# A change to a kernel

A Trainium2 kernel in raw Bass. Each change is traced through the code before it is run; then its result is given, and at the end why.

## The inputs

From the reference program:

~~~python
D_MODEL = 1024
BATCH = 1
SEQ = 256
DEPTH = 2
DA_HEADS = 4
DA_HEAD_DIM = 64
DA_WIDTH = DA_HEADS * 2 * DA_HEAD_DIM
CONV_CH = 512
CONV_WIDTH = 31
SB_HEADS = 8
SB_HEAD_DIM = 64
SB_WIDTH = SB_HEADS * SB_HEAD_DIM
N_BRANCH = 3
Q_BLOCK = 128
ROPE_THETA = 10000.0
MAX_POS_OFFSET = 1024
EPS = 1e-6
NEG_INF = -1e30
IN_SIZES = (DA_WIDTH, DA_WIDTH, DA_WIDTH, 2 * CONV_CH, SB_WIDTH, SB_WIDTH, SB_WIDTH, N_BRANCH * D_MODEL)
IN_COLS = sum(IN_SIZES)
IN_SPLITS = tuple(int(v) for v in np.cumsum(IN_SIZES)[:-1])
N_EXPERTS = 64
TOP_K = 8
N_GROUPS = 8
TOPK_GROUPS = 4
EXPERT_FF = 256
SHARED_FF = 256
ROUTED_SCALE = 2.5
EXPERT_BLOCK = 128
CTX_LEN = 256
GRID_W = 64
N_EVEN = (DEPTH + 1) // 2
N_ODD = DEPTH // 2
M_HEADS = 4
M_HEAD_DIM = D_MODEL // M_HEADS
M_WIDTH = M_HEADS * M_HEAD_DIM
M_CHUNK = 128
M_CONV = 3
P_WINDOWS = (2, 4, 8, 16)
P_GROUPS = len(P_WINDOWS)
P_GROUP_DIM = D_MODEL // P_GROUPS
P_WIDTH = P_GROUPS * P_GROUP_DIM
AB_WIDTH = M_WIDTH + P_WIDTH
def setup_inputs(seed=0):
    out = dict(first_inputs(seed))
    for name, value in second_inputs(seed + 1).items():
        if name != "x":
            out[name + "_2"] = value
    return out
def setup_inputs(seed=0):
    import zlib
    import numpy as np
    out = dict(_drawn_inputs(seed))
    spreads = {}
    factors = {'norm_mix_g': 4.078,
     'qn_g': 5.141,
     'kn_g': 6.735,
     'lam_q1': 4.167,
     'lam_k1': 6.063,
     'subln_g': 4.576,
     'b_dw': 5.315,
     'conv_ln_g': 6.273,
     'conv_ln_b': 8.0,
     'b_proj_b': 5.381,
     'g_pre_2': 3.778,
     'g_post_2': 7.163,
     'ab_mnorm_2': 22.421,
     'ab_pool_scale_2': 8.0,
     'c_sink_2': 64.0,
     'lam_q2': 2.858}
    for name, (base, spread) in spreads.items():
        noise = np.random.default_rng([zlib.crc32(name.encode()), seed]).standard_normal(out[name].shape)
        drawn = base * np.exp(spread * noise) if base else spread * noise
        out[name] = __import__('jax').numpy.asarray(drawn.astype(out[name].dtype))
    for name, factor in factors.items():
        out[name] = (out[name] * factor).astype(out[name].dtype)
    return out
~~~

## The kernel

This version passes the check below. Parts that the changes do not touch are left out, as marked.

~~~python
import math
from contextlib import ExitStack
import numpy as np
import concourse.bass as bass
from concourse import mybir
F32 = mybir.dt.float32
I32 = mybir.dt.int32
U32 = mybir.dt.uint32
ALU = mybir.AluOpType
ACT = mybir.ActivationFunctionType
AX = mybir.AxisListType.X
P = 128
D = 1024
# ... lines 14 to 25 left out
LN_EXP = "natural_log_exp_and_others"
# ... lines 27 to 32 left out
PAUSE = "pause"
CONST_COLS = {}
def make_consts():
    p = np.arange(P)
    cols = []
# ... lines 38 to 63 left out
    before = np.where(p[:, None] < p[None, :], 0.0, NEG)
# ... lines 65 to 93 left out
class Signal:
    def __init__(self, sem, name, table, ps):
        self.sem, self.name, self.table, self.ps, self.n = sem, name, table, ps, 0
    def __call__(self, *key, ps=None):
        self.n += 1
        if key:
            assert key not in self.table, key
            self.table[key] = (self.sem, self.n)
            if ps is not None:
                self.ps[key] = ps
        return self.sem, 1
    def also(self, *key):
        assert key not in self.table, key
        self.table[key] = (self.sem, self.n)
    def all(self):
        return self.sem, self.n
class Kit:
    def __init__(self, nc, ctx, I, consts, out):
        self.nc, self.ctx, self.I, self.consts, self.out = nc, ctx, I, consts, out
        self.te, self.ac, self.ve, self.gp, self.sp = nc.tensor, nc.scalar, nc.vector, nc.gpsimd, nc.sync
        self.ev, self.ps = {}, {}
        self.pe = Signal(self.sem("matmul_done"), "pe", self.ev, self.ps)
        self.act = Signal(self.sem("act_done"), "act", self.ev, self.ps)
        self.dve = Signal(self.sem("dve_done"), "dve", self.ev, self.ps)
        self.pool = Signal(self.sem("pool_done"), "pool", self.ev, self.ps)
# ... lines 119 to 125 stand in the diff
        self.until = [() for _ in range(8)]
        self.rot, self.turn, self.te_seen = list(range(8)), 0, {}
        self.items, self.flat = [], {}
    def sem(self, name):
        return self.ctx.enter_context(self.nc.semaphore(name))
    def sb(self, name, shape):
        return self.ctx.enter_context(self.nc.sbuf_tensor(name, shape, F32))
    def bank(self, *until, only=None):
        if only is None:
            only = self.rot[self.turn % len(self.rot)]
            self.turn += 1
        for key in self.until[only]:
            sem, value = yield key
            if self.te_seen.get(sem.name, 0) < value:
                self.te.wait_ge(sem, value)
                self.te_seen[sem.name] = value
        self.until[only] = until
        return self.banks[only]
# ... lines 144 to 149 left out
        if self.over or (self.need is not None and self.need not in K.ev):
# ... lines 151 to 157 left out
def run(K, programs, lasting=()):
# ... lines 159 to 177 left out
    for _ in range(n):
        yield PAUSE
def meet(K, eng, own, name, wait=True):
    K.ev[("end", name, own.name)] = own.all()
    if wait:
        for other in ("pe", "act", "dve", "pool"):
            sem, value = yield ("end", name, other)
            if value > 0 and not (other == "pe" and own.name == "pe"):
                eng.wait_ge(sem, value)
def products(te, o, pairs, first=True, last=True, lax=False):
    for i, (l, r) in enumerate(pairs):
        ins = te.matmul(o, l, r, start=(first and i == 0), stop=(last and i == len(pairs) - 1), skip_group_check=lax)
    return ins
class Arena:
    def __init__(self, K, at=0):
        self.K, self.at = K, at
# ... lines 194 to 203 left out
def memory(K):
    nc, ctx = K.nc, K.ctx
    K.cst = K.sb("cst", [P, K.consts.shape[1]])
    K.ring_t = K.sb("ring", [P, UNITS * UNIT])
    K.xT = K.sb("xT", [P, 8, 512])
    K.hT = K.sb("hT", [P, 4096])
    K.par = K.sb("par", [P, 928])
    K.ar = K.sb("ar", [P, AR_COLS])
    K.banks = [ctx.enter_context(nc.psum_tensor(f"ps{i}", [P, 512], F32)) for i in range(8)]
    K.wdw = [K.sb(f"wdw{l}", [P, 124]) for l in range(LAYERS)]
    K.pmisc = K.sb("pmisc", [P, P])
    K.cosT, K.sinT = K.sb("cosT", [P, 256]), K.sb("sinT", [P, 256])
    K.landed = [K.sem(f"ring_landed{i}") for i in range(UNITS + 1)]
    K.mod_kept = [nc.dram_tensor(f"mod_kept{i}", (8, D), F32).ap() for i in range(4)]
    K.s_more = [[K.sem(f"more_landed{l}{i}") for i in range(2)] for l in range(LAYERS)]
    K.more = [[Signal(K.sem(f"more_{n}{l}"), n, K.ev, K.ps) for n in ("pe", "act", "dve")] for l in range(LAYERS)]
    K.h = K.hT[:, 0:2048].rearrange("p (k t) -> p k t", k=8)
    K.merged = K.hT[:, 2048:4096].rearrange("p (k t) -> p k t", k=8)
    K.ident, K.ones = C(K, "ident"), C(K, "ones")
    at = [0]
    def col(n):
# ... lines 225 to 228 left out
    K.craw = col(24).rearrange("p (c k) -> p c k", c=3)
    K.cact = col(24).rearrange("p (c k) -> p c k", c=3)
    K.bmod = [col(48).rearrange("p (j k) -> p j k", j=6) for _ in range(LAYERS)]
    K.bmod2 = [col(24).rearrange("p (j k) -> p j k", j=3) for _ in range(2)]
    K.gmix, K.gffn, K.gpre, K.gpost = [[col(8) for _ in range(2)] for _ in range(4)]
    K.brow = [col(64) for _ in range(LAYERS)]
    K.bgate, K.sink = col(4), col(16)
    K.mods = [col(48).rearrange("p (c j k) -> p c j k", c=1, j=6) for _ in range(LAYERS)]
    K.mods2 = [col(48).rearrange("p (c j k) -> p c j k", c=2, j=3) for _ in range(2)]
    K.neglam, K.sublnS = [[col(1) for _ in range(LAYERS)] for _ in range(2)]
    K.lams, K.lexp = col(4), col(4)
    K.amix, K.affn = [[col(8) for _ in range(LAYERS)] for _ in range(2)]
    K.sc2, K.gt2 = [[col(16).rearrange("p (s k) -> p s k", s=2) for _ in range(2)] for _ in range(2)]
    K.e_x, K.t_x = [[col(MORE) for _ in range(LAYERS)] for _ in range(2)]
    K.e_int = [col(MORE).bitcast(I32) for _ in range(LAYERS)]
    K.n_int = [col(1).bitcast(I32) for _ in range(LAYERS)]
def C(K, name):
    o, n = CONST_COLS[name]
    return K.cst[:, o:o + n]
def k_major(flat, n, k=8):
    return flat[:, 0:k * n].rearrange("p (k n) -> p k n", k=k)
def beside_x(e):
    return e % 4 == 1 and e < LAST_ASIDE
def ring_plan(K):
    I = K.I
    def cols(key, w, c0, n, units):
        src = w.rearrange("(p k) n -> p k n", k=8)[:, :, c0:c0 + n]
        K.plan(key, units, [(lambda f: k_major(f, n), src)])
# ... lines 257 to 260 left out
        src = w.rearrange("(k p) n -> p k n", k=8)[:, 4 * q:4 * q + 4, :]
        K.plan(key, 2, [(lambda f: k_major(f, D, 4), src)])
    def rows(key, w, k, units):
        src = w.rearrange("(c p) n -> p c n", c=k)
# ... lines 265 to 319 left out
    K.plan(("ctx",), 1, [(lambda f: f.rearrange("p (i d) -> p i d", i=2), I["ctx_2"][0].rearrange("(i p) d -> p i d", p=P))])
    abw = I["ab_w_in_2"][0]
    cols(("gates",), abw, 7 * D, 16, 1)
    rows(("poolw",), I["ab_pool_w_2"][0].rearrange("g c d -> (g c) d"), 8, 1)
    for g in range(4):
        cols(("pin", g), abw, 5 * D + g * 256, 256, 1)
        cols(("pgate", g), abw, 6 * D + g * 256, 256, 1)
    for h in range(4):
        for n, b in (("q", 0), ("k", 1), ("v", 2), ("o", 3), ("z", 4)):
            cols((n, h), abw, b * D + h * 256, 256, 1)
# ... lines 330 to 336 stand in the diff
    pos, live = 0, []
    K.loads = []
    for key, units, parts, place in K.items:
        if place:
            K.flat[key] = place[0]
            K.loads.append((key, place[1], [(dst(place[0]), src) for dst, src in parts]))
# ... lines 343 to 346 left out
        K.flat[key] = K.ring_t[:, pos * UNIT:(pos + units) * UNIT]
        K.loads.append((key, [("used", *x[2]) for x in under], [(dst(K.flat[key]), src) for dst, src in parts]))
        pos += units
def sp_program(K):
# ... lines 351 to 354 left out
    sp.dma_start(K.gmix[0], by_feature(K.I["norm_mix_g"][0])).then_inc(K.s_part, 16)
    counts = [0] * len(landed)
    for n, (key, under, parts) in enumerate(K.loads):
# ... lines 358 to 362 left out
        for dst, src in parts:
            sp.dma_start(dst, src).then_inc(landed[k], 16)
# ... lines 365 to 374 left out
    arena = Arena(K, 10360)
    K.rows, K.lamrow, K.posi = arena(3, P), arena(8, 64), arena(256)
    K.posf, K.ang, K.rn, K.wrap = [arena(256) for _ in range(4)]
    K.rt0 = arena(2, 1024)
    K.xin = K.hT[:, 0:2048].rearrange("p (i d) -> p i d", i=2)
    I = K.I
    K.misc, at = [], 0
    K.misc_rows = []
# ... lines 383 to 400 left out
    K.n_rows = at
    K.PM = {k: K.pmisc[:, o:o + n] for k, o, n in K.misc}
def act_params(K):
    ac, I = K.ac, K.I
    for q, v in enumerate((I["c"][0], I["c_ctx_2"], I["c_2"][0])):
        ac.dma_start(K.craw[:, q, :], by_feature(v)).then_inc(K.s_c, 16)
def by_feature(v):
    return v.rearrange("(p k) -> p k", k=8)
def pool_params(K):
    I = K.I
    K.gp.wait_ge(*(yield ("ring", "mod", 0, 1, 1)))
    def load(dst, src, slow=False):
        K.gp.dma_start(dst, src, allow_slow_non_contiguous=slow).then_inc(K.s_par, 16)
# ... lines 414 to 417 left out
    for dst, src in K.misc_rows:
# ... lines 419 to 430 left out
        for dst, n in ((K.gpre, "g_pre_2"), (K.gpost, "g_post_2")):
# ... lines 432 to 440 left out
def pe_mod_rows(K, name, l, j, col, only=None):
    te = K.te
# ... lines 443 to 456 left out
    te, rows = K.te, pe_mod_rows(K, "mod", 0, j, first_cond(K))
# ... lines 458 to 462 left out
        ins = te.matmul(b[:, 4 * k:4 * k + 4], K.rt0[:, j, k::8], K.ident[:, 0::32], start=True, stop=True)
# ... lines 464 to 489 left out
def pe_mod_later(K, l, n0, n1, bank=None):
    for name, q, j in later_parts(l)[n0:n1]:
        col = first_cond(K) if name == "mod" else (lambda kk: K.cact2[:, kk, :])
        yield from pe_mod_rows(K, name, q, j, col, only=bank)
def act_mod_later(K, l, n0, n1):
    first = len(early_parts(l))
    for n in range(n0, n1):
        yield from act_mod_row(K, l, first + n)
def pool_mods(K, l, n0, n1):
    gp, parts = K.gp, early_parts(l) + later_parts(l)
    for n in range(n0, min(n1, len(parts))):
        key = parts[n]
        r = 4 if key[0] == "mod" else 8
        kept, col = K.mod_kept[n % 4], K.mcol[n]
# ... lines 504 to 513 left out
    ve = K.ve
# ... lines 515 to 517 left out
def dve_mod_part(K, l, key):
    name, q, j = key
    col = K.mcol[(early_parts(l) + later_parts(l)).index(key)]
# ... lines 521 to 529 left out
        for k0 in (0, 4):
# ... lines 531 to 536 left out
        for k0 in (0, 4):
# ... lines 538 to 547 left out
    te = K.te
# ... lines 549 to 556 left out
    ac = K.ac
# ... lines 558 to 572 left out
    te = K.te
# ... lines 574 to 582 left out
    ac = K.ac
# ... lines 584 to 592 left out
    ve, own = K.ve, K.dve.all
# ... lines 594 to 636 left out
def act_norm_sum(K, tag, c0, n, sq, r, before, table=True):
    ac = K.ac
# ... lines 639 to 647 left out
    ac.activation(r, r, ACT.Exp, scale=-0.5).then_inc(*K.act("rstd", tag))
def act_norm_shift(K, tag, n, h, shift):
    for k in range(8):
        for s in range(n // 256):
            seg = slice(s * 256, (s + 1) * 256)
            K.ac.wait_ge(*(yield ("normed", tag, k, s)))
            K.ac.activation(h[:, k, seg], h[:, k, seg], ACT.Identity,
                            bias=shift[s][:, k:k + 1]).then_inc(*K.act("h", tag, k, s))
def act_norm(K, tag, c0, n, h, shift, sq, r, before, table=True):
    yield from act_norm_sum(K, tag, c0, n, sq, r, before, table)
    yield from act_norm_shift(K, tag, n, h, shift)
def pe_norm(K, tag, n, sq):
    b = yield from K.bank(("rstd", tag))
    for k in range(8):
        if k % 2 == 0:
            K.te.wait_ge(*(yield ("sq", tag, k)))
        ins = K.te.matmul(b[:, 0:n], K.ones, sq[:, k, :], start=(k == 0), stop=(k == 7))
    ins.then_inc(*K.pe("norm_sum", tag, ps=b))
def dve_norm(K, tag, c0, n, h, scale, r):
    ve = K.ve
    ve.wait_ge(*(yield ("rstd", tag)))
    for k in range(8):
        for s in range(n // 256):
            seg = slice(s * 256, (s + 1) * 256)
            ve.scalar_tensor_tensor(h[:, k, seg], K.xT[:, k, c0 + s * 256:c0 + (s + 1) * 256], scale[s][:, k:k + 1],
                                    r[:, seg], ALU.mult, ALU.mult).then_inc(*K.dve("normed", tag, k, s))
# ... lines 674 to 676 left out
    arena = Arena(K)
    K.sq8, K.r1 = arena(8, 256), arena(256)
    arena = Arena(K)
    K.qR, K.kR = arena(4, 256), arena(4, 256)
    K.va, K.vc = arena(2, 512), arena(2, 512)
    K.hpad, K.acc = arena(4, 286), arena(4, 256)
    K.qc, K.kc = K.merged[:, 0:4, :], K.merged[:, 4:8, :]
    keep = arena.at
    K.q_raw, K.q_sq, K.q_t1, K.q_r = [[arena(2, 256) for _ in range(2)] for _ in range(4)]
    arena = Arena(K, keep)
    K.oa, K.oc = arena(4, 256), arena(4, 256)
    K.diff = [dict(s=arena(2, 256), a=arena(256), st=arena(8), at=arena(3, P), o=arena(256)) for _ in range(2)]
    K.stick_z, K.stick_e = [[arena(384) for _ in range(2)] for _ in range(2)]
    K.lnm, K.lnr = arena(256), arena(256)
    K.rt1 = [arena(1024) for _ in range(2)]
    K.mcol = [arena(8, 8) for _ in range(6)]
    room = arena(256)
    K.mcol += [room[:, n * 64:(n + 1) * 64].rearrange("p (a b) -> p a b", a=8) for n in range(4)]
    K.cact2 = room.rearrange("p (a b) -> p a b", a=8)
    K.gate_a = K.xT[:, :, 0:256]
    K.ob = K.hpad[:, :, 0:256]
    arena = Arena(K)
    K.f_y, K.sg = [arena(256) for _ in range(3)], arena(8, 256)
# ... lines 700 to 776 left out
def act_projections(K, l):
# ... lines 778 to 803 left out
    for it in range(4):
        gain = K.PM["qn_g" if it < 2 else "kn_g", l]
# ... lines 806 to 1578 left out
def choose(K, dve, lists, x0, s):
# ... lines 1580 to 1583 left out
    for b in range(2):
# ... lines 1585 to 1587 left out
        for a, src in enumerate((posm, mk)):
# ... lines 1589 to 1592 left out
            dst = at[:, b, :] if a == 0 else K.more_tok_w[:, b, :, 1]
# ... lines 1594 to 1704 left out
def sp_more_first(K, l, n):
# ... lines 1706 to 1714 left out
    dst, name, k = ((a[:, 0, :], "w1", 8), (a[:, 1, :], "w3", 8), (b, "w2", 2))[m]
# ... lines 1716 to 1811 left out
def act_sum(K, l):
    for i in range(2):
        for q in range(2):
            K.ac.activation(K.y_s[:, i, q * 512:(q + 1) * 512], K.banks[2 * i + q][:, :],
                            ACT.Copy).then_inc(*K.act("y", l, i, q))
# ... lines 1817 to 1833 left out
def second_memory(K):
# ... lines 1835 to 1859 left out
    K.dm = [K.ym[:, 7, :].rearrange("p (j t) -> p j t", j=4),
            K.cst[:, causal:causal + 512].rearrange("p (j t) -> p j t", j=4)]
    rows, more = [arena(512) for _ in range(4)], K.cst[:, recip:recip + 768]
    K.Cd = [[(rows[0], 0), (rows[1], 0), (more[:, 0:256], 256), (more[:, 512:640], 384)],
# ... lines 1864 to 1870 stand in the diff
    K.at1 = [arena(256) for _ in range(2)]
# ... lines 1872 to 1880 stand in the diff
    for q in range(2):
        dve_scale(K, K.sc2[l][:, q, :], K.mods2[l][:, q, 1, :], K.gpre[l])
        K.ve.tensor_tensor(K.gt2[l][:, q, :], K.mods2[l][:, q, 2, :], K.gpost[l], ALU.mult).then_inc(*K.dve())
    K.dve.also("scales2", l)
    K.ve.wait_ge(*K.dve.all())
def pe_scan(K):
    te, h = K.te, K.h2
    w = K.flat["gates",][:, 0:128].rearrange("p (k n) -> p k n", k=8)
    b = yield from K.bank(("g16",))
    te.wait_ge(*(yield ("ring", "gates")))
    products(te, b[0:16, :], [(w[:, kk, :], h[:, kk, :]) for kk in range(8)]).then_inc(*K.pe("g16_ps", ps=b))
# ... lines 1892 to 1909 left out
def act_scan(K):
# ... lines 1911 to 1913 left out
    ac.activation(K.g16[0:16, :], K.ps["g16_ps",][0:16, :], ACT.Copy).then_inc(*K.act("g16"))
    yield PAUSE
    for t in range(4):
        ac.wait_ge(*(yield ("gate_rows_ps", t)))
        ac.activation(K.gates[0:4, t, :], K.ps["gate_rows_ps", t][0:4, :], ACT.Identity,
                      bias=K.bgate[0:4, t:t + 1]).then_inc(*K.act("gate_rows", t))
        yield PAUSE
    for d in range(2):
        if d == 1:
            ac.wait_ge(*(yield ("scan_turned", 0)))
        ac.wait_ge(*K.act.all())
        ac.activation(e, K.gates[0:4, 2 * d + 1, :], ACT.Abs).then_inc(*K.act())
        ac.wait_ge(*K.act.all())
        ac.activation(e, e, ACT.Exp, scale=-1.0).then_inc(*K.act())
        yield PAUSE
        ac.wait_ge(*K.act.all())
        ac.activation(e, e, ACT.Ln, bias=K.ones[0:4, 0:1]).then_inc(*K.act("log_f", d))
# ... lines 1931 to 2014 left out
def act_pools(K):
    ac = K.ac
    shift = [K.mods2[0][:, 0, 0, :], K.mods2[0][:, 1, 0, :]]
# ... lines 2018 to 2107 left out
def decayed(K, d, i, t0, t1):
    tile, first = K.Cd[d][i]
    return tile[:, t0 - first:t1 - first]
def pe_project(K, n, hd, c):
    w = k_major(K.flat[n, hd], 256)
    b = yield from K.bank(("m_conv", n, hd, c))
    if c == 0:
        K.te.wait_ge(*(yield ("ring", n, hd)))
# ... lines 2116 to 2119 left out
def pe_outer(K, hd):
    te, h = K.te, K.h2
    w = k_major(K.flat["o", hd], 256)
    te.wait_ge(*(yield ("ring", "o", hd)))
# ... lines 2124 to 2131 left out
    te.wait_ge(*(yield ("ring", "z", hd)))
    for c in range(2):
        b = yield from K.bank(("z_gate", hd, c), only=6 + c)
        for half in range(2):
            cols = slice(half * 256, half * 256 + 256)
            products(te, b[:, cols], [(w[:, kk, c * P:(c + 1) * P], h[:, kk, cols])
                                      for kk in range(8)]).then_inc(*K.pe("z_ps", hd, 2 * c + half, ps=b))
            yield PAUSE
    K.pe.also("used", "z", hd)
def pe_finish(K, hd):
    for c in range(2):
        b = yield from K.bank(("ym", hd, c))
        if c == 0:
            K.te.wait_ge(*(yield ("hs_normed", hd)))
# ... lines 2146 to 2155 stand in the diff
        if hd > 0:
            yield from pe_finish(K, hd - 1)
        for c in range(2):
            yield from pe_project(K, "k", hd, c)
        w = k_major(K.flat["v", hd], 256)
        te.wait_ge(*(yield ("ring", "v", hd)))
        for j in range(4):
            b = yield from K.bank(("v", hd, j))
            products(te, b[:, 0:256], [(h[:, kk, j * P:(j + 1) * P], w[:, kk, :])
                                       for kk in range(8)]).then_inc(*K.pe("v_ps", hd, j, ps=b))
        K.pe.also("used", "v", hd)
# ... lines 2167 to 2182 left out
        for d in range(2):
            for j in range(4):
# ... lines 2185 to 2195 left out
                products(te, b[:, 0:257], [(decayed(K, d, i, j * P, (j + 1) * P), K.vaug[:, i, :])
                                           for i in src]).then_inc(*K.pe("hs_ps", hd, d, j, ps=b))
        while (yield from step(outer)):
            pass
    yield from pe_about_pools(K)
    yield from pe_finish(K, 3)
# ... lines 2202 to 2207 stand in the diff
                ac.wait_ge(*(yield ("m_ps", n, hd, c)))
                if (n, c) == ("q", 0):
                    for key in (("upads_zero",), ("k_conv_done", hd - 1) if hd else ("upads_zero",)):
# ... lines 2211 to 2214 left out
                ac.activation(K.upad[:, :, 1:257], segments(K.ps["m_ps", n, hd, c][:, :]),
                              ACT.Copy).then_inc(*K.act("m_conv", n, hd, c))
        for j in range(4):
# ... lines 2218 to 2220 left out
            ac.activation(K.vaug[:, j, 0:256], K.ps["v_ps", hd, j][:, 0:256], ACT.Copy).then_inc(*K.act("v", hd, j))
        for d in range(2):
# ... lines 2223 to 2226 left out
            for i, rest in enumerate(taken(d)):
                bias = K.acol[:, i, d, hd:hd + 1]
                ac.activation(decayed(K, d, i, i * P, (i + 1) * P), K.dm[d][:, i, :], ACT.Exp, bias=bias).then_inc(*K.act())
                for r0, r1 in rest:
                    ac.activation(decayed(K, d, i, r0, r1), ps[:, r0:r1], ACT.Exp, bias=bias).then_inc(*K.act())
# ... lines 2232 to 2246 left out
        for j in range(4):
            ac.activation(K.oh[:, j, :], K.hs[:, j, :], ACT.Square,
                          accum_out=K.ss8[:, j:j + 1]).then_inc(*K.act("hs_sq", hd, j))
        ac.wait_ge(*(yield ("hs_inv", hd)))
        ac.activation(K.ss8[:, 4:8], K.ss8[:, 4:8], ACT.Sqrt).then_inc(*K.act("hs_rstd", hd))
def dve_finish(K, hd):
    for c in range(2):
        K.ve.wait_ge(*(yield ("hs_turned", hd, c)))
        K.ve.wait_ge(*(yield ("z_gate", hd, c)))
        K.ve.scalar_tensor_tensor(K.ym[:, 2 * hd + c, :], K.ps["hs_turned", hd, c][:, :],
                                  K.PM["mnorm"][:, 2 * hd + c:2 * hd + c + 1], K.zT[:, c, :], ALU.mult,
                                  ALU.mult).then_inc(*K.dve("ym", hd, c))
# ... lines 2259 to 2264 stand in the diff
        ve.wait_ge(*own())
        for n in ("q", "k"):
            for c in range(2):
# ... lines 2268 to 2292 left out
        for d in range(2):
            for j in range(4):
                st = K.stt[:, j, 2 * d:2 * d + 1]
                ve.wait_ge(*(yield ("den", hd, d, j)))
                ps = K.ps["hs_ps", hd, d, j]
                ve.tensor_tensor(st, st, K.ecol[:, j, d, hd:hd + 1], ALU.max).then_inc(*K.dve())
                ve.wait_ge(*own())
                ve.reciprocal(st, st).then_inc(*K.dve())
# ... lines 2301 to 2317 left out
    yield from dve_finish(K, 3)
def pool_heads(K):
    gp = K.gp
# ... lines 2321 to 2426 stand in the diff
                               for kk in range(8)]).then_inc(*K.pe("ak_ps", a, ps=b))
        yield from pe_swap(K, 7 + a)
    for j in range(4):
        b = yield from K.bank(("av", j))
        products(te, b[:, 0:256], [(h[:, kk, j * P:(j + 1) * P], w[:, kk, 256:512])
# ... lines 2432 to 2434 left out
    K.pe.also("used", "ckv")
def pe_swap(K, n):
    b = yield from K.bank(("a_sin", n))
    K.te.wait_ge(*(yield ("aq", n) if n < 8 else ("ak", n - 8)))
# ... lines 2439 to 2450 stand in the diff
    for a in range(2):
        ac.wait_ge(*(yield ("a_rope", 8 + a)))
        for u in range(2):
            for half in (0, 64):
                ac.activation(K.akd[half:half + 64, 2 * a + u, :], K.ak[u * 64:u * 64 + 64, a, :],
                              ACT.Copy).then_inc(*K.act())
    K.act.also("akd")
    for j in range(4):
        ac.wait_ge(*(yield ("av_ps", j)))
        ac.activation(K.av[:, j, :], K.ps["av_ps", j][:, 0:256], ACT.Copy).then_inc(*K.act("av", j))
def turned_pairs(K):
# ... lines 2462 to 2472 stand in the diff
        ve.wait_ge(*(yield ("a_cos", n)))
        ve.tensor_tensor(dst, dst, t1, ALU.add).then_inc(*K.dve("a_rope", n))
def pool_attention_start(K):
    K.gp.wait_ge(K.s_late, 16)
    for n, dst in enumerate(turned_pairs(K)):
        K.gp.wait_ge(*(yield ("a_sw", n)))
        K.gp.tensor_tensor(dst, dst, C(K, "ax_cos"), ALU.mult).then_inc(*K.pool("a_cos", n))
def pe_gate_z(K):
    te, hx = K.te, K.h2[:, :, 256:512]
    w = k_major(K.flat["cz",], D)
    te.wait_ge(*(yield ("ring", "cz")))
    for ch in range(8):
        b = yield from K.bank(("az_raw", ch), only=6 + ch % 2)
        pairs = [(w[:, kk, ch * P:(ch + 1) * P], hx[:, kk, :]) for kk in range(8)]
        for n in range(0, 8, 2):
            ins = products(te, b[:, 0:256], pairs[n:n + 2], first=(n == 0), last=(n == 6))
            if n < 6:
                yield PAUSE
        ins.then_inc(*K.pe("az_ps", ch, ps=b))
# ... lines 2492 to 2504 stand in the diff
        yield from pause(3)
        ac.wait_ge(*(yield ("az_ps", ch)))
        if ch >= 2:
            ac.wait_ge(*(yield ("az", ch - 2)))
        ps = K.ps["az_ps", ch][:, 0:256]
# ... lines 2510 to 2522 stand in the diff
        e = K.at1[ch % 2]
        gp.wait_ge(*(yield ("az_raw", ch)))
# ... lines 2525 to 2533 left out
def pe_half(K, i, own_bank, bk):
    te, M = K.te, K.head[i]
    s, p, cols = M["s"], M["p"], slice(i * P, (i + 1) * P)
# ... lines 2537 to 2565 left out
def act_half(K, i):
    ac, M = K.ac, K.head[i]
    s, p, st = M["s"], M["p"], M["st"]
    for ch in range(8):
        yield from pause(3)
        ac.wait_ge(*(yield ("a_max", ch, i)))
        for u in range(2):
            if u == 0 and ch > 0:
                ac.wait_ge(*(yield ("a_turned", ch - 1, i, 1)))
            ac.activation(s[:, u, :], K.ps["a_qk", ch, i, u][:, :], ACT.Exp, bias=st[:, 1, u:u + 1], scale=0.125,
                          accum_out=st[:, 2, u:u + 1]).then_inc(*K.act("a_exp", ch, i, u))
# ... lines 2577 to 2590 left out
def dve_half(K, i):
    ve, own, M = K.ve, K.dve.all, K.head[i]
    s, st = M["s"], M["st"]
    band = C(K, "band")[:, i * P:(i + 1) * P]
    far = slice(256 + (1 - i) * P, 256 + (2 - i) * P)
    for ch in range(8):
# ... lines 2597 to 2620 left out
        cols = slice(i * P, (i + 1) * P)
# ... lines 2622 to 2644 left out
def pe_output(K, i, banks):
    w = k_major(K.flat["cout",], D)
    if i == 0:
        K.te.wait_ge(*(yield ("ring", "cout")))
# ... lines 2649 to 2654 left out
    if i == 1:
        K.pe.also("used", "cout")
def act_output(K, i):
    ac, an = K.ac, K.an[:, i, :]
    for q in range(2):
        ac.wait_ge(*(yield ("y_ps", i, q)))
        ac.activation(K.ay[:, i, q * 512:(q + 1) * 512], K.ps["y_ps", i, q][:, :], ACT.Square,
                      accum_out=an[:, q:q + 1]).then_inc(*K.act("y_sq", i, q))
    ac.wait_ge(*(yield ("y_sum", i)))
    ac.activation(an[:, 3:4], an[:, 2:3], ACT.Ln, bias=C(K, "eps"), scale=1.0 / D).then_inc(*K.act())
    ac.wait_ge(*K.act.all())
    ac.activation(an[:, 3:4], an[:, 3:4], ACT.Exp, scale=-0.5).then_inc(*K.act("y_rstd", i))
# ... lines 2667 to 2673 stand in the diff
    for q in range(2):
# ... lines 2675 to 2688 stand in the diff
        yield from act_output(K, i)
def dve_attention(K):
# ... lines 2691 to 2772 left out
def kernel(**inputs):
# ... lines 2774 to 2781 left out
    table = make_consts()
# ... lines 2783 to 2788 left out
~~~

## The check

Each version is built for the chip and then run in the instruction-level simulator with its race detector on. The run must end, and the outputs must be finite and agree with the reference within bounds. A version can fail by a data race, a semaphore race, a deadlock, NaN or inf, wrong values, a read of memory that it has not written, or a refusal by the build. The simulator fills memory that was never written with NaN and refuses most reads of bytes that still belong to an earlier tile.

## Change 1, to the kernel above

~~~diff
--- before.py
+++ after.py
@@ -119,7 +119,9 @@
         self.s_c, self.s_x = self.sem("cond_landed"), self.sem("x_landed")
         self.s_first, self.s_part = self.sem("first_consts_landed"), self.sem("first_params_landed")
         self.s_kept, self.s_col = self.sem("mod_rows_kept"), self.sem("mod_columns_landed")
-        self.s_gain, self.s_late = self.sem("gain_row_landed"), self.sem("late_consts_landed")
+        self.s_rows, self.s_late = self.sem("gain_rows_kept"), self.sem("late_consts_landed")
+        self.s_gains = [self.sem(f"gain_landed{i}") for i in range(3)]
+        self.s_tok = self.sem("ctx_by_tokens_landed")
         self.s_par, self.s_out = self.sem("params_landed"), self.sem("out_written")
         self.n_par = self.n_kept = 0
         self.n_gather = [0, 0]
@@ -330,7 +332,8 @@
     for j in (1, 0):
         rows(("about", j), I["ab_w_out_2"][0, j * D:(j + 1) * D, :], 8, 4)
     cw = I["c_w_in_2"][0]
-    cols(("cq",), cw, 0, D, 4)
+    for j in range(4):
+        cols(("cq", j), cw, j * 256, 256, 1)
     cols(("ckv",), cw, D, 512, 2)
     cols(("cz",), cw, D + 512, D, 4)
     rows(("cout",), I["c_w_out_2"][0], 8, 4)
@@ -1864,7 +1867,11 @@
             [(rows[2], 0), (rows[3], 0), (more[:, 640:768], 256), (more[:, 256:512], 256)]]
     K.stt, K.ss8 = arena(4, 4), arena(8)
     arena = Arena(K, after_y)
-    K.pn_sq, K.pn_r = [arena(512) for _ in range(2)], arena(512)
+    K.ab_gain, K.h_tok = arena(2, 1024), [arena(1024) for _ in range(2)]
+    K.ab_add, K.ab_sq = arena(1024), arena(1024)
+    K.ab_st = arena(4, 8)
+    flat = K.xT.rearrange("p k t -> p (k t)")
+    K.x_tok, K.ctx_tok = [flat[:, n:n + 2048].rearrange("p (i d) -> p i d", i=2) for n in (0, 2048)]
     arena = Arena(K)
     K.aq, K.az, K.ao = arena(8, 256), arena(8, 256), arena(8, 256)
     K.ak, K.av, K.akd = arena(2, 512), arena(4, 256), arena(4, 512)
@@ -1872,9 +1879,8 @@
     K.head = [dict(s=arena(2, 512), p=arena(2, 4, P), st=arena(8, 2)) for _ in range(2)]
     K.neg_sink = arena(16)
     K.gain, K.an = arena(2, 512), arena(2, 4)
-    K.gain_row = K.nc.dram_tensor("gain_row", (1, D), F32).ap()
+    K.gain_row = K.nc.dram_tensor("gain_row", (3, D), F32).ap()
     K.ay = K.hT[:, 0:2048].rearrange("p (i d) -> p i d", i=2)
-    K.xo = K.hT[:, 2048:4096].rearrange("p (i d) -> p i d", i=2)
 def segments(a):
     return a.rearrange("p (s t) -> p s t", s=2)
 def dve_scales2(K, l):
@@ -2146,10 +2152,25 @@
         for j in range(4):
             ins = K.te.transpose(b[:, j * P:(j + 1) * P], K.hs[:, j, c * P:(c + 1) * P], K.ident)
         ins.then_inc(*K.pe("hs_turned", hd, c, ps=b))
+def pe_tokens(K):
+    for i in range(2):
+        for k0 in (0, 4):
+            b = yield from K.bank(("x_tok", i, k0), only=4 + 2 * i + k0 // 4)
+            for k in range(k0, k0 + 4):
+                ins = K.te.transpose(b[:, (k - k0) * P:(k - k0 + 1) * P], K.xT[:, k, 256 + i * P:256 + (i + 1) * P], K.ident)
+            ins.then_inc(*K.pe("x_back", i, k0, ps=b))
+def act_tokens(K):
+    K.ac.wait_ge(*(yield ("x_back", 1, 4)))
+    for i in range(2):
+        for k0 in (0, 4):
+            dst = K.x_tok[:, i, :].rearrange("p (d k) -> p k d", k=8)[:, k0:k0 + 4, :]
+            K.ac.activation(dst, K.ps["x_back", i, k0][:, :].rearrange("p (k t) -> p k t", k=4),
+                            ACT.Copy).then_inc(*K.act("x_tok", i, k0))
 def pe_heads(K):
     te, h = K.te, K.h2
     yield from meet(K, te, K.pe, "pools")
     K.rot, K.turn = [0, 1, 2, 3], 0
+    yield from pe_tokens(K)
     for hd in range(4):
         for c in range(2):
             yield from pe_project(K, "q", hd, c)
@@ -2202,6 +2223,7 @@
 def act_heads(K):
     ac = K.ac
     yield from meet(K, ac, K.act, "pools")
+    yield from act_tokens(K)
     for hd in range(4):
         for n in ("q", "k"):
             for c in range(2):
@@ -2259,6 +2281,7 @@
 def dve_heads(K):
     ve, own, cv = K.ve, K.dve.all, K.PM["conv"]
     yield from meet(K, ve, K.dve, "pools")
+    dve_scales2(K, 1)
     for hd in range(4):
         if hd > 0:
             yield from dve_finish(K, hd - 1)
@@ -2321,106 +2344,164 @@
     yield from meet(K, gp, K.pool, "pools")
     gp.memset(K.upad, 0.0).then_inc(*K.pool("upads_zero"))
     gp.memset(K.vaug[:, :, 256:257], 1.0).then_inc(*K.pool("v_ones"))
-def pe_project_norm(K, tag, n, pairs, sq, begun=()):
-    te = K.te
-    b = yield from K.bank(("pn_rstd", tag), only=7)
-    tot = b
-    K.rot, K.turn = list(range(7)), 0
-    for k in range(8):
-        if k < len(begun):
-            b = begun[k]
-            ins = products(te, b[:, 0:n], pairs(k)[8:], first=False, lax=True)
-        else:
-            b = yield from K.bank(("pn_y", tag, k))
-            ins = products(te, b[:, 0:n], pairs(k))
-        ins.then_inc(*K.pe("pn_ps", tag, k, ps=b))
-        if k > 0:
-            te.wait_ge(*(yield ("pn_sq", tag, k - 1)))
-            te.matmul(tot[:, 0:n], K.ones, sq[(k - 1) % 2], start=(k == 1), stop=False,
-                      skip_group_check=True).then_inc(*K.pe("pn_add", tag, k - 1))
-    te.wait_ge(*(yield ("pn_sq", tag, 7)))
-    te.matmul(tot[:, 0:n], K.ones, sq[1], start=False, stop=True,
-              skip_group_check=True).then_inc(*K.pe("pn_add", tag, 7, ps=tot))
-    K.rot, K.turn = list(range(8)), 0
-def act_project_norm(K, tag, n, gains, y, sq, r):
-    ac = K.ac
-    ac.preload_act_table_set(LN_EXP)
-    for k in range(8):
-        ac.wait_ge(*(yield ("pn_ps", tag, k)))
-        if k >= 2:
-            ac.wait_ge(*(yield ("pn_add", tag, k - 2)))
-        ps = K.ps["pn_ps", tag, k]
-        ac.activation(sq[k % 2], ps[:, 0:n], ACT.Square).then_inc(*K.act("pn_sq", tag, k))
-        for q, g in enumerate(gains):
-            seg = slice(q * 256, (q + 1) * 256)
-            ins = ac.activation(y[:, k, seg], ps[:, seg], ACT.Copy, scale=g[:, k:k + 1])
-            ins.then_inc(*K.act())
-        K.act.also("pn_y", tag, k)
-    ac.wait_ge(*(yield ("pn_add", tag, 7)))
-    ac.activation(r, K.ps["pn_add", tag, 7][:, 0:n], ACT.Ln, bias=C(K, "eps"), scale=1.0 / D).then_inc(*K.act())
-    ac.wait_ge(*K.act.all())
-    ac.activation(r, r, ACT.Exp, scale=-0.5).then_inc(*K.act("pn_rstd", tag))
-def dve_project_norm(K, tag, y, r):
-    K.ve.wait_ge(*(yield ("pn_rstd", tag)))
-    for k in range(8):
-        K.ve.tensor_tensor(y[:, k, :], y[:, k, :], r, ALU.mult).then_inc(*K.dve("pn_scaled", tag, k))
-def pool_project_norm(K, tag, c0, n, y):
-    for k in range(8):
-        xs = K.xT[:, k, c0:c0 + n]
-        K.gp.wait_ge(*(yield ("pn_scaled", tag, k)))
-        K.gp.tensor_tensor(xs, xs, y[:, k, :], ALU.add).then_inc(*K.pool("pn_x", tag, k))
-def about_pairs(K, k):
-    w = [k_major(K.flat["about", j], D) for j in range(2)]
-    return ([(w[1][:, c, k::8], K.yp[:, c, :]) for c in range(8)]
-            + [(w[0][:, c, k::8], K.ym[:, c, :]) for c in range(8)])
+    gp.wait_ge(*(yield ("x_back", 1, 4)))
+    gp.dma_start(K.ctx_tok, K.I["ctx_2"][0].rearrange("(i p) d -> p i d", p=P)).then_inc(K.s_tok, 16)
+    gp.wait_ge(*(yield ("scales2", 1)))
+    for n, col in enumerate((K.gt2[0][:, 0, :], K.gt2[0][:, 1, :], K.gt2[1][:, 1, :])):
+        gp.dma_start(by_feature(K.gain_row[n]), col).then_inc(K.s_rows, 16)
+def of_about(t):
+    c = (2, 3, 0, 1)[t] * P
+    return slice(c, c + P)
+def pe_about_half(K, t, j):
+    y, w = (K.ym, K.yp)[j], k_major(K.flat["about", j], D)
+    for q in range(2):
+        if j == 1:
+            b = yield from K.bank(("ab_sq", t, q), ("ab_scaled", t, q), only=(4, 6, 0, 2)[t] + q)
+            K.ps["ab_ps", t, q] = b
+        b = K.ps["ab_ps", t, q]
+        ins = products(K.te, b[:, :], [(y[:, c, of_about(t)], w[:, c, q * 512:(q + 1) * 512]) for c in range(8)],
+                       first=(j == 1), last=(j == 0), lax=True)
+        if j == 0:
+            ins.then_inc(*K.pe("ab_ps", t, q))
 def pe_about_pools(K):
     K.te.wait_ge(*(yield ("ring", "about", 1)))
-    K.about_begun = []
-    for k in range(2):
-        b = yield from K.bank(("pn_y", "about", k), only=4 + k)
-        products(K.te, b[:, :], about_pairs(K, k)[:8], last=False, lax=True)
-        K.about_begun.append(b)
+    yield from pe_about_half(K, 0, 1)
+def pe_next_h(K, s, only=(None,) * 4):
+    for n in range(4):
+        b = yield from K.bank(("h", ("second", 1), 2 * n, s), ("h", ("second", 1), 2 * n + 1, s), only=only[n])
+        for u in range(2):
+            K.te.wait_ge(*(yield ("h_tok", 2 * (1 - s) + u)))
+        for k in (2 * n, 2 * n + 1):
+            for u in range(2):
+                c = (k % 2) * 256 + u * P
+                ins = K.te.transpose(b[:, c:c + P], K.h_tok[u][:, k::8], K.ident)
+        ins.then_inc(*K.pe("h_turned2", s, n, ps=b))
 def pe_about(K):
-    yield from meet(K, K.te, K.pe, "heads")
-    K.te.wait_ge(*(yield ("ring", "about", 0)))
-    yield from pe_project_norm(K, "about", 512, lambda k: about_pairs(K, k), K.pn_sq, K.about_begun)
-    for j in range(2):
-        K.pe.also("used", "about", j)
+    te = K.te
+    yield from meet(K, te, K.pe, "heads")
+    te.wait_ge(*(yield ("ring", "about", 0)))
+    yield from pe_about_half(K, 0, 0)
+    for t in range(1, 4):
+        yield from pe_about_half(K, t, 1)
+        if t == 2:
+            yield from pe_next_h(K, 1, (4, 5, 6, 7))
+        if t == 3:
+            K.pe.also("used", "about", 1)
+        yield from pe_about_half(K, t, 0)
+    K.pe.also("used", "about", 0)
+    K.rot, K.turn = list(range(8)), 0
+def act_about_norm(K, t):
+    ac, st = K.ac, K.ab_st[:, t, :]
+    for q in range(2):
+        ac.wait_ge(*(yield ("ab_ps", t, q)))
+        ac.activation(K.ab_sq[:, q * 512:(q + 1) * 512], K.ps["ab_ps", t, q][:, :], ACT.Square,
+                      accum_out=st[:, q:q + 1]).then_inc(*K.act("ab_sq", t, q))
+    ac.wait_ge(*(yield ("ab_sum", t)))
+    ac.activation(st[:, 3:4], st[:, 2:3], ACT.Ln, bias=C(K, "eps"), scale=1.0 / D).then_inc(*K.act())
+    ac.wait_ge(*K.act.all())
+    ac.activation(st[:, 3:4], st[:, 3:4], ACT.Exp, scale=-0.5).then_inc(*K.act("ab_rstd", t))
+def act_next_norm(K, t):
+    ac, st = K.ac, K.ab_st[:, t, :]
+    for q in range(2):
+        ac.wait_ge(*(yield ("ab_new", t, q)))
+    ac.wait_ge(*K.act.all())
+    ac.activation(K.ab_sq, tokens_of(K, t), ACT.Square, accum_out=st[:, 4:5]).then_inc(*K.act())
+    ac.wait_ge(*K.act.all())
+    ac.activation(st[:, 5:6], st[:, 4:5], ACT.Ln, bias=C(K, "eps"), scale=1.0 / D).then_inc(*K.act())
+    ac.wait_ge(*K.act.all())
+    ac.activation(st[:, 5:6], st[:, 5:6], ACT.Exp, scale=-0.5).then_inc(*K.act("next_rstd", t))
+def tokens_of(K, t):
+    return K.x_tok[:, t, :] if t < 2 else K.ctx_tok[:, t - 2, :]
+def act_next_h(K, s):
+    for n in (0, 2):
+        K.ac.wait_ge(*(yield ("h_turned2", s, n)))
+        for k in (2 * n, 2 * n + 1):
+            src = K.ps["h_turned2", s, n][:, (k % 2) * 256:(k % 2) * 256 + 256]
+            K.ac.activation(K.h2[:, k, s * 256:(s + 1) * 256], src, ACT.Identity, bias=K.mods2[1][:, s, 0, k:k + 1],
+                            scale=K.sc2[1][:, s, k:k + 1]).then_inc(*K.act("h", ("second", 1), k, s))
+def dve_next_h(K, s):
+    for n in (1, 3):
+        K.ve.wait_ge(*(yield ("h_turned2", s, n)))
+        for k in (2 * n, 2 * n + 1):
+            src = K.ps["h_turned2", s, n][:, (k % 2) * 256:(k % 2) * 256 + 256]
+            K.ve.tensor_scalar(K.h2[:, k, s * 256:(s + 1) * 256], src, K.sc2[1][:, s, k:k + 1], K.mods2[1][:, s, 0, k:k + 1],
+                               ALU.mult, ALU.add).then_inc(*K.dve("h", ("second", 1), k, s))
 def act_about(K):
     yield from meet(K, K.ac, K.act, "heads")
-    K.ac.wait_ge(*(yield ("scales2", 1)))
-    yield from act_project_norm(K, "about", 512, [K.gt2[0][:, 0, :], K.gt2[0][:, 1, :]], K.h2, K.pn_sq, K.pn_r)
+    K.ac.preload_act_table_set(LN_EXP)
+    for t in range(2):
+        yield from act_about_norm(K, t)
+        yield from act_next_norm(K, t)
+    yield from act_next_h(K, 1)
+    yield from act_about_norm(K, 2)
+    yield from act_next_norm(K, 2)
+    yield from act_about_norm(K, 3)
+def dve_about_norm(K, t):
+    ve, st = K.ve, K.ab_st[:, t, :]
+    s = 1 if t < 2 else 0
+    ve.wait_ge(*(yield ("ab_sq", t, 1)))
+    ve.tensor_tensor(st[:, 2:3], st[:, 0:1], st[:, 1:2], ALU.add).then_inc(*K.dve("ab_sum", t))
+    if t % 2 == 0:
+        ve.wait_ge(K.s_gains[s], 16)
+    ve.wait_ge(*(yield ("ab_rstd", t)))
+    for q in range(2):
+        cols = slice(q * 512, (q + 1) * 512)
+        if t > 0:
+            ve.wait_ge(*(yield ("ab_new", t - 1, q)))
+        ve.scalar_tensor_tensor(K.ab_add[:, cols], K.ps["ab_ps", t, q][:, :], st[:, 3:4], K.ab_gain[:, s, cols], ALU.mult,
+                                ALU.mult).then_inc(*K.dve("ab_scaled", t, q))
+def dve_next_norm(K, t):
+    ve, st = K.ve, K.ab_st[:, t, :]
+    ve.wait_ge(*(yield ("next_rstd", t)))
+    if t == 2:
+        ve.wait_ge(*(yield ("h_turned2", 1, 3)))
+    ve.tensor_scalar(K.h_tok[t % 2], tokens_of(K, t), st[:, 5:6], None, ALU.mult).then_inc(*K.dve("h_tok", t))
 def dve_about(K):
     yield from meet(K, K.ve, K.dve, "heads")
-    dve_scales2(K, 1)
-    yield from dve_project_norm(K, "about", K.h2, K.pn_r)
+    for t in range(2):
+        yield from dve_about_norm(K, t)
+        yield from dve_next_norm(K, t)
+    yield from dve_next_h(K, 1)
+    yield from dve_about_norm(K, 2)
+    yield from dve_next_norm(K, 2)
+    yield from dve_about_norm(K, 3)
 def pool_about(K):
     gp = K.gp
     yield from meet(K, gp, K.pool, "heads")
-    gp.wait_ge(*(yield ("scales2", 1)))
-    gp.dma_start(by_feature(K.gain_row[0]), K.gt2[1][:, 1, :]).then_inc(K.s_gain, 16)
-    gp.wait_ge(K.s_gain, 16)
-    gp.dma_start(K.gain.rearrange("p q d -> p (q d)"), K.gain_row[0].partition_broadcast(P)).then_inc(K.s_gain, 16)
-    yield from pool_project_norm(K, "about", 0, 512, K.h2)
+    gp.wait_ge(K.s_rows, 48)
+    for n, dst in ((1, K.ab_gain[:, 1, :]), (0, K.ab_gain[:, 0, :]), (2, K.gain.rearrange("p q d -> p (q d)"))):
+        gp.dma_start(dst, K.gain_row[n].partition_broadcast(P)).then_inc(K.s_gains[n], 16)
+    for t in range(4):
+        if t == 2:
+            gp.wait_ge(K.s_tok, 16)
+        for q in range(2):
+            cols = slice(q * 512, (q + 1) * 512)
+            x = tokens_of(K, t)[:, cols]
+            gp.wait_ge(*(yield ("ab_scaled", t, q)))
+            gp.tensor_tensor(x, x, K.ab_add[:, cols], ALU.add).then_inc(*K.pool("ab_new", t, q))
 def pe_attention_start(K):
     te, h = K.te, K.h2
     hx = h[:, :, 256:512]
-    yield from pe_norm(K, ("second", 1), 512, K.sq8b)
-    w = k_major(K.flat["cq",], D)
-    te.wait_ge(*(yield ("ring", "cq")))
     for n in range(8):
+        w = k_major(K.flat["cq", n // 2], 256)
         b = yield from K.bank(("aq", n))
+        if n % 2 == 0:
+            te.wait_ge(*(yield ("ring", "cq", n // 2)))
         for kk in range(8):
             if n == 0:
                 te.wait_ge(*(yield ("h", ("second", 1), kk, 1)))
-            ins = te.matmul(b[:, 0:256], w[:, kk, n * P:(n + 1) * P], hx[:, kk, :], start=(kk == 0), stop=(kk == 7))
+            ins = te.matmul(b[:, 0:256], w[:, kk, (n % 2) * P:(n % 2 + 1) * P], hx[:, kk, :], start=(kk == 0), stop=(kk == 7))
         ins.then_inc(*K.pe("aq_ps", n, ps=b))
-        if n == 7:
-            K.pe.also("used", "cq")
+        if n % 2 == 1:
+            K.pe.also("used", "cq", n // 2)
         if n > 0:
             yield from pe_swap(K, n - 1)
+        if n == 5:
+            yield from pe_next_h(K, 0)
     w = k_major(K.flat["ckv",], 512)
     te.wait_ge(*(yield ("ring", "ckv")))
+    for kk in range(8):
+        te.wait_ge(*(yield ("h", ("second", 1), kk, 0)))
     for a in range(2):
         b = yield from K.bank(("ak", a))
         products(te, b[:, :], [(w[:, kk, a * P:(a + 1) * P], h[:, kk, :])
@@ -2439,12 +2520,13 @@
     K.te.matmul(b[:, 0:256], C(K, "swap_pair"), turned_pairs(K)[n], start=True, stop=True).then_inc(*K.pe("a_sw", n, ps=b))
 def act_attention_start(K):
     ac = K.ac
-    shift = [K.mods2[1][:, 0, 0, :], K.mods2[1][:, 1, 0, :]]
-    yield from act_norm(K, ("second", 1), 0, 512, K.h2, shift, K.sq8b, K.r1b,
-                        lambda k: (("pn_x", "about", k), ("pn_x", "about", k + 1)), table=False)
     for n in range(8):
         ac.wait_ge(*(yield ("aq_ps", n)))
         ac.activation(K.aq[:, n, :], K.ps["aq_ps", n][:, 0:256], ACT.Copy).then_inc(*K.act("aq", n))
+        if n == 1:
+            yield from act_next_norm(K, 3)
+        if n == 5:
+            yield from act_next_h(K, 0)
     for a in range(2):
         ac.wait_ge(*(yield ("ak_ps", a)))
         ac.activation(K.ak[:, a, :], K.ps["ak_ps", a][:, :], ACT.Copy).then_inc(*K.act("ak", a))
@@ -2462,11 +2544,12 @@
     return [K.aq[:, n, :] for n in range(8)] + [K.ak[:, a, 256:512] for a in range(2)]
 def dve_attention_start(K):
     ve = K.ve
-    for k in range(8):
-        ve.wait_ge(*(yield ("pn_x", "about", k)))
-    yield from dve_norm(K, ("second", 1), 0, 512, K.h2, [K.sc2[1][:, 0, :], K.sc2[1][:, 1, :]], K.r1b)
     for n, dst in enumerate(turned_pairs(K)):
         t1 = K.at1[n % 2]
+        if n == 2:
+            yield from dve_next_norm(K, 3)
+        if n == 5:
+            yield from dve_next_h(K, 0)
         ve.wait_ge(*(yield ("a_sw", n)))
         ve.tensor_tensor(t1, K.ps["a_sw", n][:, 0:256], C(K, "ax_sin"), ALU.mult).then_inc(*K.dve("a_sin", n))
         ve.wait_ge(*K.dve.all())
@@ -2492,13 +2575,6 @@
         if ch == 7:
             K.pe.also("used", "cz")
         yield PAUSE
-    for i in range(2):
-        for k0 in (0, 4):
-            b = yield from K.bank(("xo", i, k0), only=6 + k0 // 4)
-            for k in range(k0, k0 + 4):
-                ins = te.transpose(b[:, (k - k0) * P:(k - k0 + 1) * P], K.xT[:, k, 256 + i * P:256 + (i + 1) * P], K.ident)
-            ins.then_inc(*K.pe("x_back", i, k0, ps=b))
-            yield PAUSE
 def act_gate_z(K):
     ac = K.ac
     for ch in range(8):
@@ -2510,13 +2586,6 @@
         ac.activation(K.at1[ch % 2], ps, ACT.Exp, scale=-1.0).then_inc(*K.act())
         ac.activation(K.az[:, ch, :], ps, ACT.Copy).then_inc(*K.act("az_raw", ch))
         yield PAUSE
-    for i in range(2):
-        for k0 in (0, 4):
-            ac.wait_ge(*(yield ("x_back", i, k0)))
-            dst = K.xo[:, i, :].rearrange("p (d k) -> p k d", k=8)[:, k0:k0 + 4, :]
-            ac.activation(dst, K.ps["x_back", i, k0][:, :].rearrange("p (k t) -> p k t", k=4),
-                          ACT.Copy).then_inc(*K.act("xo", i, k0))
-            yield PAUSE
 def pool_gate_z(K):
     gp = K.gp
     for ch in range(8):
@@ -2667,7 +2736,7 @@
 def dve_output(K, i):
     ve, an = K.ve, K.an[:, i, :]
     if i == 0:
-        ve.wait_ge(K.s_gain, 32)
+        ve.wait_ge(K.s_gains[2], 16)
     ve.wait_ge(*(yield ("y_sq", i, 1)))
     ve.tensor_tensor(an[:, 2:3], an[:, 0:1], an[:, 1:2], ALU.add).then_inc(*K.dve("y_sum", i))
     ve.wait_ge(*(yield ("y_rstd", i)))
@@ -2675,14 +2744,13 @@
         ve.scalar_tensor_tensor(K.ay[:, i, q * 512:(q + 1) * 512], K.ps["y_ps", i, q][:, :], an[:, 3:4], K.gain[:, q, :],
                                 ALU.mult, ALU.mult).then_inc(*K.dve("y", i, q))
     y = K.ay[:, i, 512:1024]
-    ve.wait_ge(*(yield ("xo", i, 4)))
+    ve.wait_ge(*(yield ("ab_new", i, 1)))
     ve.wait_ge(*K.dve.all())
-    ve.tensor_tensor(y, y, K.xo[:, i, 512:1024], ALU.add).then_inc(*K.dve("out", i, 1))
+    ve.tensor_tensor(y, y, K.x_tok[:, i, 512:1024], ALU.add).then_inc(*K.dve("out", i, 1))
 def pool_output(K, i):
     y = K.ay[:, i, 0:512]
-    K.gp.wait_ge(*(yield ("xo", i, 4)))
     K.gp.wait_ge(*(yield ("y", i, 0)))
-    K.gp.tensor_tensor(y, y, K.xo[:, i, 0:512], ALU.add).then_inc(*K.pool("out", i, 0))
+    K.gp.tensor_tensor(y, y, K.x_tok[:, i, 0:512], ALU.add).then_inc(*K.pool("out", i, 0))
 def act_attention(K):
     yield from heads_side_by_side(act_half(K, 0), act_half(K, 1), act_gate_z(K), pause(0))
     for i in range(2):
~~~

### Trace

1. Hunks in order.
- Semaphores: `s_gain` becomes `s_rows`, `s_gains[0..2]` and `s_tok`.
- Ring: `cq` becomes four one-unit items.
- Arena at `after_y`: `ab_gain` 2048 columns, `h_tok` 2×1024, `ab_add` 1024, `ab_sq` 1024, `ab_st` 32. `x_tok` and `ctx_tok` lie over `K.xT`. `gain_row` gets three rows and `xo` goes.
- Heads: `pe_tokens` uses banks 4..7, `act_tokens` copies to `x_tok`, and `dve_scales2(K, 1)` moves up. The pool adds the ctx DMA and three gain-row DMAs.
- About: the feature-major norm becomes token-major, with banks 4,5 / 6,7 / 0,1 / 2,3 for t = 0..3 and `pe_next_h`.
- Attention start: `act_next_norm(K, 3)`, `dve_next_norm(K, 3)` and the s=0 half of `next_h` are interleaved with `aq`, `a_sw` and `at1`.
- Gate and output: the `xo` transposes go; outputs read `x_tok` and wait on `s_gains[2]`.

2. Semaphores. The three row DMAs share `s_rows`, and the only wait is for the full 48. Each `s_gains[n]` receives one 16. `s_tok` receives 16 and the pool waits for it at t=2. The Trainium skill's DMA page says only the full increment proves landing; all of these wait for it. Closed.

3. Ring. `cols(("cq", j), cw, j * 256, 256, 1)` is 8·256 = 2048 columns, the size of the one-unit ctx item (2·1024). The PE waits for `cq n//2` at even n and releases it at odd n. Column `(n % 2) * P` is right for n=0, 5 and 7. Placement lines are left out; load order still follows use order.

4. Is `xT` overwritten while read? `act_tokens` and the ctx DMA both wait for `x_back` 1,4, the last transpose. TensorE matmuls complete in program order, so all four are done. Earlier users are behind `meet(... "pools")`. For i=1, k=7 the bank slice is 384:512 and the destination feature is d·8+7, matching `by_feature`. Closed.

5. Accumulation. t=0, j=1 starts banks 4 and 5 in `pe_about_pools`. `pe_finish(K, 3)` takes rotation 0..3, so 4 and 5 stay untouched until j=0 adds without a start. t=1 uses 6,7, t=2 uses 0,1, t=3 uses 2,3. `of_about` gives 256, 384, 0, 128, so t<2 is x and s=1 takes gain row 1. Consistent.

6. Can the about phase deadlock? ACT t=0 goes `ab_sq`, `ab_sum` (DVE), `ab_rstd`, `ab_scaled` (DVE), `ab_new` (pool), `next_rstd`, `h_tok`. `pe_next_h(K, 1, (4,5,6,7))` needs `ab_scaled` 0 and 1 and `h_tok` 0 and 1, none of which needs t=2 output. ACT and DVE then drain n=0,2 and n=1,3. DVE t=2 waits `h_turned2` 1,3 before reusing `h_tok[0]`. No cycle.

7. Can attention start deadlock? The PE rotates aq0 b0, aq1 b1, sw0 b2, aq2 b3, sw1 b4, aq3 b5, sw2 b6, aq4 b7, sw3 b0, aq5 b1, sw4 b2, then `pe_next_h(K, 0)` on b3..b6, held for aq2, a_sin1, aq3, a_sin2. DVE reaches `h_tok` 3 at n=2 after ACT's norm following aq1. DVE's `next_h` at n=5 follows a_sw4, which the PE issues first. No cycle.

8. Do the new buffers survive until attention start reads them? The attention arena starts at 0: `aq`, `az`, `ao` end at 6144; `ak` 7168; `av` 8192; `akd` 10240; `at1` 10240..10752; the two heads (2064 each) end at 14880; `neg_sink` 14896; `gain` 14896..15920. The line setting `after_y` is left out. Its name and the two 4096-column outputs `ym` and `yp` point to 8192, though this is an inference. Then `ab_gain` is 8192..10240, `h_tok[0]` 10240..11264, `h_tok[1]` 11264..12288, `ab_add` to 13312, `ab_sq` to 14336, `ab_st` to 14368.

9. `ab_gain` against `akd`: ACT writes `akd` only after `a_rope` 8, which DVE signals after its last `ab_scaled`. Closed. `gain` clears `ab_st` by 528 columns. `aq` lies on `ym`, and `aq_ps` follows all about matmuls on the PE. Closed.

10. `h_tok[0]` against `at1`: both begin at 10240. `h_tok` 2 is written to `K.h_tok[t % 2]` in `dve_about`. Its reader is `K.h_tok[u][:, k::8]` in `pe_next_h(K, 0)`, after PE trip n=5. DVE trip n=0 runs `ve.tensor_tensor(t1, K.ps["a_sw", n]...)` into 10240..10496, before that read. Trips 1 and 3 write 10496..10752, and trips 2 and 4 rewrite the first part. Does a wait close it? The PE waits for `h_tok` 3, signalled at DVE n=2, which leaves trips 2, 3 and 4 unordered with the transposes. Trip 4 waits only for `a_sw` 4, issued by the PE just before the transposes. Bank waits reach a_sin2 at most. Nothing orders trip 4 with the read.

11. Does this depend on exactly 8192? Up to 8703, `h_tok[0]` still meets `at1`. From 8721, `ab_st` or `ab_sq` meets the `gain` DMA, which waits only for `s_rows` and the heads meeting, until far larger values. At 4096 (one output elsewhere), `ab_st` begins at 10240 and meets `at1` while ACT writes row t=3. Only narrow or distant placements escape. The old version held just `pn_sq` and `pn_r` there, finished before `at1`.

12. Remaining reads. `pool_output` and `dve_output` read `x_tok` after `ab_new`. `tensor_scalar` takes one PSUM input with pointer scalars, the pool touches only SBUF, and `h` for s=0 is awaited before `ckv`. These close.

13. Forecast: the protocol is sound apart from the overlay. `at1` writes would meet PE reads of `h_tok[0]` with no ordering, reported as a data race; stale rows would also give wrong context values. The uncertainty is the unprinted `after_y`.

Verdict before the run: it fails with a data race (chance of passing: 35 in 100).

### Result

The version failed with a data race.

~~~text
RaceCondition: Single-core race (core 0)
WRITE(ring) without proper synchronization with prior op READ(ring) which is PE instruction #5726, but this WRITE is only synchronized with PE instructions through #5725. The current op is SDMA packets on HWDGE queue of SP (qSPDynamicHW) engines 0,1,2,3,4,5,6,7,8,9,10,11,12,13,14,15 (#515 on engine 0).
Prior Instruction I-20471 :  PE Matmult out=[dt.float32@ps2_set:[[512, 128], [1, 512]]] in=[dt.float32@ring_set+8192:[[22528, 128], [1, 512]], dt.float32@ar_set+128:[[15976, 128], [1, 128]]] start_tensor_calc=True stop_tensor_calc=False tile_size=(128, 128) tile_position=(0, 0) 
Current Instruction I-20523 :  SP DMACopy wait:S[matmul_done]>=997 out=[dt.float32@ring_set+8192:[[22528, 128], [256, 8], [1, 256]]] in=[dt.float32@in_c_w_in_2_set:[[2560, 1024], [1, 1], [1, 256]]] queue=qSPDynamicHW mode=Copy oob_is_err=True cce_op=AluOpType.bypass single_packet=False ant_dge_precooked=False  update:S[ring_landed9]+=16
~~~

## Trying a fix

SP's load of `cq` into `ring` column 8192 waits for `matmul_done` 997, which covers PE instruction #5725; #5726 still reads there. That read writes `ps2` from `ar` column 128 with a start: `pe_about_half(K, 3, 1)`, q=0, reading `about` 1. Its j=1 products carry no increment, yet the change's `K.pe.also("used", "about", 1)` follows them, so it publishes the count left by t=2's j=0. The release needs a count from the last j=1 product; incrementing there keeps it before t=3's j=0. Other printed `also` releases follow counted products. Step 10's separate overlay is mended too: with `after_y` likely 8192, `at1` overwrites `h_tok[0]` before PE reads it. Placing `at1` before `akd` moves it onto `ab_gain`.

~~~diff
--- before.py
+++ after.py
@@ -1875,6 +1875,7 @@
     arena = Arena(K)
     K.aq, K.az, K.ao = arena(8, 256), arena(8, 256), arena(8, 256)
-    K.ak, K.av, K.akd = arena(2, 512), arena(4, 256), arena(4, 512)
+    K.ak, K.av = arena(2, 512), arena(4, 256)
     K.at1 = [arena(256) for _ in range(2)]
+    K.akd = arena(4, 512)
     K.head = [dict(s=arena(2, 512), p=arena(2, 4, P), st=arena(8, 2)) for _ in range(2)]
     K.neg_sink = arena(16)
@@ -2364,4 +2365,6 @@
         if j == 0:
             ins.then_inc(*K.pe("ab_ps", t, q))
+        else:
+            ins.then_inc(*K.pe())
 def pe_about_pools(K):
     K.te.wait_ge(*(yield ("ring", "about", 1)))
~~~

The release now counts t=3's q=1 product, and TensorE completes in order. Eight extra increments move only later counts. `at1` becomes 8192..8704: there `ab_gain` row 0, q=0 is last read by `ab_scaled` 3,0, which bank 2 awaits before `a_sw` 0. `akd` becomes 8704..10752, written only after `a_rope` 8, hence after the transposes. Arena totals stay equal. The unprinted `after_y` and untested later code remain the risk. Chance of passing: 77 in 100.

The patched version passed the check.

The run confirms the patched version under the check; it was not run on a chip. The patch cures the fault and keeps the change: `about` 1 is still released before t=3's j=0. The release did not need the last j=1 product's own count: an increment on a later matmul, with the release recorded after it, would also be safe. No run tested either hunk alone; the `at1` hunk rests on 8192 as a guess at the unprinted `after_y`. "Other printed `also` releases follow counted products" is unshown for `ckv` and `cout`, because the lines that would show the increments of their last products are left out.

## Why change 1 failed

The rule comes from the code: `also` stores the current `self.n`, so a release must be recorded after an increment issued at or after the last read of its ring item. The Trainium skill's TensorE page says matmuls complete in program order, so one increment on the last reading matmul covers the earlier ones.

Before the change, both `about` releases stood after `pe_project_norm`, whose products each incremented through `pn_ps`.

A chip could be harmed: nothing orders the reported DMA after the four t=3 matmuls that read its columns (`c` 0 and 1, for both `q`), and new weights could enter the sums (not run).

The trace in hindsight. The outcome was right by a wrong cause: step 13 chose the `at1` overlay, not the ring. Step 3 checked the `cq` releases, and no step examined the count recorded for `about` 1.

Step 9, "`aq` lies on `ym`", is false: the reported j=1 matmul reads `yp`, and its address puts the start of `yp` at column 0 of the arena, where `aq` begins. Step 13, "the protocol is sound apart from the overlay", is false because of the early release.

Steps 8, 10 and 11 rest on the unprinted `after_y`. The failing run stopped before attention start and does not report the overlay. If the base is 8192, trip 0 overwrites `h_tok[0]` before its transposes can be issued, so the values would be wrong whatever the order of trip 4. The patched version moves `at1` off that buffer in the same run, so the overlay remains likely, not proven.

To carry over. When a change moves the reads of a ring item, their increments or its release, check that each `also("used", ...)` follows an increment issued at or after the last read of that ring item.
